# A change to a kernel

A Trainium2 kernel in Tile for eight cores. Each change is traced through the code before it is run; then its result is given, and at the end why.

## The inputs

From the reference program:

~~~python
D_MODEL = 1024
BATCH = 1
SEQ = 512
DEPTH = 2
N_MIXERS = 2
N_HEADS = 16
A_LATENT = 128
A_VHEAD = 64
IDX_HEADS = 8
IDX_DIM = 64
TOPK_MAX = 256
Q_BLOCK = 128
B_KV_HEADS = 2
B_HEAD_DIM = 64
WINDOW = 128
D_FF = ((8 * D_MODEL + 3 * 256 - 1) // (3 * 256)) * 256
REL_BUCKETS = 32
REL_MAX_DIST = 128
EPS = 1e-6
A_SIZES = [N_HEADS * A_LATENT, A_LATENT, IDX_HEADS * IDX_DIM, IDX_DIM, IDX_HEADS]
A_IN = sum(A_SIZES)
B_SIZES = [N_HEADS * B_HEAD_DIM, B_KV_HEADS * B_HEAD_DIM, B_KV_HEADS * B_HEAD_DIM]
B_IN = sum(B_SIZES)
N_A_LAYERS = (DEPTH + 1) // 2
N_B_LAYERS = DEPTH // 2
kernel_name = "hybrid_dsa_swa_sink_t5bias_swiglu"
_drawn_inputs = setup_float32
def setup_float32(seed: int = 0) -> dict:
    key = jax.random.key(0)
    ks = jax.random.split(key, 20)
    f = jnp.float32
    def w(k, shape, fan_in):
        return jax.random.normal(k, shape, f) * (fan_in ** -0.5)
    def gain(k, shape):
        return 1.0 + 0.02 * jax.random.normal(k, shape, f)
    return {
        "x": jax.random.normal(ks[0], (BATCH, SEQ, D_MODEL), f),
        "rel_bias": 0.5 * jax.random.normal(ks[1], (REL_BUCKETS, N_HEADS), f),
        "attn_norm": gain(ks[2], (DEPTH, D_MODEL)),
        "ffn_norm": gain(ks[3], (DEPTH, D_MODEL)),
        "final_norm": gain(ks[4], (D_MODEL,)),
        "a_w_in": w(ks[5], (N_A_LAYERS, D_MODEL, A_IN), D_MODEL),
        "a_latent_norm": gain(ks[6], (N_A_LAYERS, A_LATENT)),
        "a_w_uv": w(ks[7], (N_A_LAYERS, N_HEADS, A_LATENT, A_VHEAD), A_LATENT),
        "a_w_out": w(ks[8], (N_A_LAYERS, N_HEADS * A_VHEAD, D_MODEL), N_HEADS * A_VHEAD),
        "b_w_in": w(ks[9], (N_B_LAYERS, D_MODEL, B_IN), D_MODEL),
        "b_b_in": 0.02 * jax.random.normal(ks[10], (N_B_LAYERS, B_IN), f),
        "b_sinks": 0.5 * jax.random.normal(ks[11], (N_B_LAYERS, N_HEADS), f),
        "b_w_out": w(ks[12], (N_B_LAYERS, N_HEADS * B_HEAD_DIM, D_MODEL), N_HEADS * B_HEAD_DIM),
        "b_b_out": 0.02 * jax.random.normal(ks[13], (N_B_LAYERS, D_MODEL), f),
        "ffn_w_gate_up": w(ks[14], (DEPTH, D_MODEL, 2 * D_FF), D_MODEL),
        "ffn_w_down": w(ks[15], (DEPTH, D_FF, D_MODEL), D_FF),
    }
def setup_float32(seed=0):
    import zlib
    import numpy as np
    out = dict(_drawn_inputs(seed))
    spreads = {}
    factors = {'ffn_norm': 2.842,
     'final_norm': 8.289,
     'a_latent_norm': 6.796,
     'b_b_in': 21.914,
     'b_sinks': 31.51,
     'b_b_out': 18.451}
    for name, (base, spread) in spreads.items():
        noise = np.random.default_rng([zlib.crc32(name.encode()), seed]).standard_normal(out[name].shape)
        drawn = base * np.exp(spread * noise) if base else spread * noise
        out[name] = __import__('jax').numpy.asarray(drawn.astype(out[name].dtype))
    for name, factor in factors.items():
        out[name] = (out[name] * factor).astype(out[name].dtype)
    return out
def setup_inputs():
    return {k: jnp.asarray(v).astype(jnp.bfloat16) for k, v in setup_float32(0).items()}
~~~

## The kernel

This version passes the check below. Parts that the changes do not touch are left out, as marked.

~~~python
import ml_dtypes
import numpy as np
import concourse.bass as bass
from concourse import mybir
G8 = [list(range(8))]
BF = mybir.dt.bfloat16
F32 = mybir.dt.float32
AF = mybir.ActivationFunctionType
ALU = mybir.AluOpType
AX = mybir.AxisListType
NEG = -1e30
DFF_C = 352
EPS = 1e-6
ALL = ("core_a", "core_b", "hbm")
def input_shard_spec():
    return {
        "rel_bias": (None, ALL),
        "a_w_uv": (None, ALL, None, None),
        "a_w_out": (None, None, ALL),
        "b_sinks": (None, ALL),
        "b_w_out": (None, None, ALL),
        "ffn_w_down": (None, None, ALL),
    }
def _bucket(n):
    n = np.maximum(n, 0)
    nf = np.maximum(n, 16).astype(np.float32)
    large = 16 + (np.log(nf / np.float32(16)) / np.float32(np.log(8.0)) * np.float32(16)).astype(np.int32)
    large = np.minimum(large, 31)
    return np.where(n < 16, n, large)
# ... lines 30 to 61 left out
class Plan:
    LAT = 0.16
    def __init__(self, slots):
        self.eng = {}
        self.done = {}
        self.slots = {k: [0.0] * n for k, n in slots.items()}
        self.run_list = []
        self.fill = None
        self.slack = 0.05
    def add(self, gen, at=0.0, prio=None, first=None):
        self.run_list.append([gen, first, at, prio or (lambda: (0, 0))])
    def _start(self, rq):
# ... lines 74 to 94 left out
    def _step(self, item, token):
        try:
            item[1] = item[0].send(token)
            item[1]["at"] = item[2]
        except StopIteration:
            self.run_list.remove(item)
# ... lines 101 to 141 left out
def rq(eng, deps=(), alloc=(), held=None, free=(), sets=None, dma=0.0, alt=None, bias=None):
    return dict(eng=eng, deps=deps, alloc=list(alloc), held=[] if held is None else held, free=free, sets=sets, dma=dma, alt=alt, bias=bias or {})
def mm(n, cols=128):
    return n * max(0.035, 0.066 * cols / 128)
def act(cols):
    return (cols + 130) / 1200.0
def dve(cols):
    return (cols + 65) / 960.0
def kernel(tc, ins, outs):
    nc = tc.nc
    ins = {k: v[:] for k, v in ins.items()}
    pid = nc.partition_id()
    C = _consts()
# ... lines 155 to 159 left out
    line = nc.dram_tensor("bias_line", [2, 768], BF)
    with tc.sbuf_pool(name="w", bufs=1) as wp, tc.sbuf_pool(name="s", bufs=1) as sp, \
            tc.psum_pool(name="pbig", bufs=1) as pbig, tc.psum_pool(name="pfl", bufs=1) as pfl, tc.manual_schedule():
        def big(slot, shape, dt=F32):
            if isinstance(slot, tuple):
                slot = slot[1]
            return pbig.tile(shape, dt, name=f"big{slot}", tag=f"b{slot}")
        zf = sp.tile([128, 512], BF, name="zf")
        nc.vector.memset(zf[:], 0.0)
        flt = pfl.tile([128, 512], F32, name="flt")
        def keep_warm(n):
            for _ in range(n):
                nc.tensor.matmul(flt[:], lhsT=zf[:, 0:128], rhs=zf[:], start=True, stop=True)
        fpool = tc.sbuf_pool(name="f", bufs=1)
        fp = fpool.__enter__()
        nc.scalar.preload_act_table_set("natural_log_exp_and_others")
        kvh = pid // 4
        xrow = fp.tile([64, 1024], BF, name="xrow")
        xv = ins["x"][0].rearrange("(j r) d -> r j d", r=8)
        eyes = sp.tile([128, 384], BF, name="eyes")
        vec = fp.tile([16, 128], BF, name="vec")
        win = ins["a_w_in"][0].rearrange("(k p) f -> p k f", p=128)
        w_ki = fp.tile([128, 8, 72], BF, name="w_ki")
        w_qi = [fp.tile([128, 2, 640], BF, name=f"w_qi{c}") for c in range(4)]
        rbx = fp.tile([33, 2], BF, name="rbx")
        oh = fp.tile([33, 768], BF, name="oh")
        self_ = sp.tile([128, 144], F32, name="self")
        latg = fp.tile([64, 128], BF, name="latg")
        cm1 = sp.tile([128, 64], F32, name="cm1")
        cm2 = sp.tile([128, 128], F32, name="cm2")
        w_q = wp.tile([128, 8, 256], BF, name="w_q")
        def load_qi(e, c):
            e.dma_start(out=w_qi[c][:], in_=win[:, 2 * c:2 * c + 2, 2048:2688])
        nc.gpsimd.dma_start(out=vec[:], in_=ins["attn_norm"].rearrange("l (k p) -> (l k) p", p=128))
        nc.gpsimd.dma_start(out=rbx[0:32, :], in_=ins["rel_bias"])
        nc.gpsimd.dma_start(out=oh[:], in_=d_oh[:])
        nc.scalar.dma_start(out=eyes[:], in_=d_eyes[:])
        nc.scalar.dma_start(out=w_ki[:], in_=win[:, :, 2688:2760])
# ... lines 198 to 201 left out
        load_qi(nc.sync, 3)
        nc.gpsimd.dma_start(out=self_[:], in_=d_sel[:])
        nc.gpsimd.dma_start(out=latg[:], in_=ins["a_latent_norm"].to_broadcast([64, 128]))
        ident = eyes[:, 0:128]
        anti = eyes[:, 128:256]
        perm = eyes[:, 256:384]
        nc.vector.memset(rbx[32:33, :], NEG)
        ones = sp.tile([128, 128], BF, name="ones")
        nc.vector.memset(ones[:], 1.0 / 1024)
        epsc = sp.tile([128, 1], F32, name="epsc")
        nc.vector.memset(epsc[:], EPS)
        vec2 = sp.tile([5, 128], BF, name="vec2")
        w_uv = wp.tile([128, 2, 64], BF, name="w_uv")
        w_ao = wp.tile([128, 8, 128], BF, name="w_ao")
        w_bqk = wp.tile([128, 8, 256], BF, name="w_bqk")
        sinkb = sp.tile([128, 2], BF, name="sinkb")
        w_bo = wp.tile([128, 8, 128], BF, name="w_bo")
        w_gu = [wp.tile([128, 8, 2, 352], BF, name=f"w_gu{l}") for l in range(2)]
        w_dn = [[wp.tile([128, n, 128], BF, name=f"w_dn{l}_{f}") for f, n in enumerate((8, 8, 6))] for l in range(2)]
        bwin = ins["b_w_in"][0].rearrange("(k p) f -> p k f", p=128)
        kx = sp.tile([128, 8, 64], F32, name="kx")
        kvx = sp.tile([128, 4, 128], BF, name="kvx")
        kvtx = sp.tile([128, 8, 64], BF, name="kvtx")
        hx0 = sp.tile([128, 8, 8, 16], BF, name="hx0")
        hx1 = sp.tile([128, 8, 8, 48], BF, name="hx1")
        mx1 = sp.tile([128, 8, 64], BF, name="mx1")
        mx2 = sp.tile([128, 8, 128], BF, name="mx2")
        ovx = [[sp.tile([128, 8, 128], BF, name=f"ovx{b}") for b in range(4)]] * 2
        acx = [[[sp.tile([128, n, 128], BF, name=f"acx{b}_{f}") for f, n in enumerate((8, 8, 6))] for b in range(4)]] * 2
        agx = [[sp.tile([128, 8, 128], BF, name=f"agx{b}") for b in range(4)]] * 3
        ssx = [[sp.tile([8, 128], F32, name=f"ssx{s}_{b}") for b in range(4)] for s in range(3)]
        ox = [sp.tile([128, 8, 130], BF, name=f"ox{b}") for b in range(4)]
        outsx = [kx[:], kvx[:], kvtx[:], hx0[:], hx1[:], mx1[:], mx2[:]] + [t[:] for r in ovx[:1] + agx[:1] + ssx + [ox] for t in r] + [t[:] for r in acx[0] for t in r]
        NS = 7 + 8 + 24 + 12 + 12 + 4
        with tc.collective(replica_groups=G8, shared_outs=outsx, sems=NS) as cc:
            slot = [0]
            def send(dst, src, acq=None, **kw):
                s = cc.sems[slot[0]]
                slot[0] += 1
                inc = cc.remote_dma_broadcast_einops(dst, src, remote_sem=s, **kw)
                cc.wait_inc(s, inc, acquire=[dst if acq is None else acq])
            qbd = fp.tile([128, 3, 2, 4, 16], F32, name="qbd")
            nc.vector.memset(qbd[:], 0.0)
            selw = fp.tile([128, 3, 240], F32, name="selw")
            nc.vector.memset(selw[:], 0.0)
            nc.gpsimd.memset(vec2[:], 0.0)
            own = bass.ds(pid * 128, 128)
            nc.gpsimd.dma_start(out=vec2[0:2, :], in_=ins["ffn_norm"][:, own])
            nc.gpsimd.dma_start(out=vec2[2:3, :], in_=ins["attn_norm"][1:2, own])
            nc.gpsimd.dma_start(out=vec2[3:4, :], in_=ins["final_norm"][own].rearrange("(o p) -> o p", o=1))
            gfin = sp.tile([128, 128], BF, name="gfin")
            nc.gpsimd.dma_start(out=gfin[:], in_=ins["final_norm"][own].rearrange("(o p) -> o p", o=1).to_broadcast([128, 128]))
            bb = sp.tile([128, 256], BF, name="bb")
            for c, o, n in ((0, pid * 128, 128), (128, kvh * 64 + 1024, 64), (192, kvh * 64 + 1152, 64)):
                nc.gpsimd.dma_start(out=bb[:, c:c + n], in_=ins["b_b_in"][:, bass.ds(o, n)].to_broadcast([128, n]))
            nc.gpsimd.dma_start(out=vec2[4:5, :], in_=ins["b_b_out"][:, own])
            nc.gpsimd.dma_start(out=sinkb[:], in_=ins["b_sinks"].to_broadcast([128, 2]))
            keep_warm(7)
            gps = big(2, [128, 16], BF)
            nc.tensor.transpose(gps[:], vec[:], ident[0:16, 0:16])
            gA = sp.tile([128, 16], F32, name="gA")
            nc.vector.tensor_copy(gA[:], gps[:])
            xps = [big(i, [128, 4, 64], BF) for i in range(2)]
            for k in range(8):
                nc.tensor.transpose(xps[k // 4][:, k % 4, :], xrow[:, 128 * k:128 * k + 128], ident[0:64, 0:64])
            keep_warm(1)
            xg0 = fp.tile([128, 8, 64], F32, name="xg0")
            sq0 = fp.tile([128, 8, 64], BF, name="sq0")
            hh = fp.tile([128, 8, 64], BF, name="hh")
            hl = fp.tile([128, 8, 64], BF, name="hl")
            hv = [slice(0, 4), slice(4, 8)]
            for i in range(2):
                nc.scalar.activation(sq0[:, hv[i]], xps[i][:], AF.Square)
                nc.vector.tensor_tensor(out=xg0[:, hv[i]], in0=xps[i][:], in1=gA[:, hv[i]].unsqueeze(2).to_broadcast([128, 4, 64]), op=ALU.mult)
            rs0 = fp.tile([128, 64], F32, name="rs0")
            for i in range(2):
                nc.scalar.copy(hh[:, hv[i]], xg0[:, hv[i]])
                nc.vector.tensor_tensor(out=hl[:, hv[i]], in0=xg0[:, hv[i]], in1=hh[:, hv[i]], op=ALU.subtract)
            sm0 = big(2, [128, 512])
            ss0 = sm0[:, 0:64]
            for k in range(8):
                nc.tensor.matmul(ss0, lhsT=ones[:], rhs=sq0[:, k, :], start=(k == 0), stop=(k == 7))
            def rstd(out, mean):
                nc.scalar.activation(out, mean, AF.Ln, bias=epsc[0:mean.shape[0], 0:1])
                nc.scalar.activation(out, out, AF.Exp, scale=-0.5)
            rstd(rs0[:], ss0)
            kps = big(3, [72, 64])
            keep_warm(1)
            for i, h in enumerate((hh, hl)):
                for k in range(8):
                    nc.tensor.matmul(kps[:], lhsT=w_ki[:, k, :], rhs=h[:, k, :], start=(k == 0 and i == 0), stop=(k == 7 and i == 1))
            ki = fp.tile([128, 64], F32, name="ki")
            wT = fp.tile([8, 48], F32, name="wT")
            nc.vector.tensor_tensor(out=ki[0:64, :], in0=kps[0:64, :], in1=rs0[0:64, :], op=ALU.mult)
            gki = nc.vector.tensor_tensor(out=ki[64:128, :], in0=kps[0:64, :], in1=rs0[0:64, :], op=ALU.mult)
            send(kx[:], ki[:], repeat="R p f -> S p R f")
            h0 = fp.tile([128, 8, 64], BF, name="h0")
            gh0 = nc.vector.tensor_tensor(out=h0[:], in0=xg0[:], in1=rs0[:].unsqueeze(1).to_broadcast([128, 8, 64]), op=ALU.mult)
            h0a = fp.tile([128, 8, 16], BF, name="h0a")
            h0b = fp.tile([128, 8, 48], BF, name="h0b")
# ... lines 302 to 304 left out
            def after(dma, g):
                tc.add_manual_dep(dma.ins, g.ins.name, mybir.DependencyInfo(mybir.DependencyClass.Sync, mybir.DependencyReason.DATA), reason="order the loads")
            after(nc.sync.dma_start(out=w_q[:], in_=win[:, :, bass.ds(pid * 256, 256)]), gki)
            qps = [big(4, [128, 48])[:], big(2, [128, 48])[:], big(5, [128, 48])[:], big(6, [128, 48])[:]]
            for c in range(4):
# ... lines 310 to 314 left out
                if c == 2:
                    wps2 = big(3, [128, 3, 16])
                    nc.tensor.matmul(wps2[:].rearrange("p g t -> p (g t)"), lhsT=self_[0:8, 16:144], rhs=wT[:], start=True, stop=True)
                    wtmp = fp.tile([128, 3, 16], F32, name="wtmp")
                    nc.vector.tensor_tensor(out=wtmp[:], in0=wps2[:], in1=self_[:, 0:16].unsqueeze(1).to_broadcast([128, 3, 16]), op=ALU.mult)
                    nc.gpsimd.tensor_copy(selw[:, :, 112:128], wtmp[:])
                if c == 0:
                    keep_warm(1)
                    lsb = fp.tile([2, 768], BF, name="lsb")
# ... lines 324 to 331 left out
                    hk = sp.tile([128, 2, 2, 256], BF, name="hk")
# ... lines 333 to 336 left out
                    xo = sp.tile([128, 4, 128], BF, name="xo")
# ... lines 338 to 346 left out
            sc1 = sp.tile([128, 64], F32, name="sc1")
            sc2 = sp.tile([128, 128], F32, name="sc2")
            rw = [fp.tile([128, 128 * (g + 2)], F32, name=f"rw{g}") for g in range(3)]
            fin = [None, None]
            def dots(bk, g, c0, n, eng):
                dps = big(bk, [128, 512])
                nb = n // 128
                nc.tensor.matmul(dps[:, 0:n].rearrange("p (b r t) -> p b r t", r=8, t=16), lhsT=qbd[:, g].rearrange("p a j t -> p (a j t)"),
                                 rhs=kx[:].rearrange("p r (b t) -> p b r t", b=4)[:, c0 // 128:c0 // 128 + nb], start=True, stop=True)
                if eng:
                    nc.scalar.activation(rw[g][:, c0:c0 + n], dps[:, 0:n], AF.Relu)
                else:
                    nc.vector.tensor_scalar(out=rw[g][:, c0:c0 + n], in0=dps[:, 0:n], scalar1=0.0, scalar2=None, op0=ALU.max)
            def headsum(sps, gs, xs):
                last = (gs[-1], 3)
                for g in gs:
                    n = 32 * (g + 2)
                    for q in range(4):
                        x = 112 - 32 * q - 16 * xs[g]
                        nc.tensor.matmul(sps[:, 0:n], lhsT=selw[:, g, x:x + 128], rhs=rw[g][:, q * n:q * n + n], start=(g == gs[0] and q == 0), stop=((g, q) == last))
            def topk(key, sc, w, dst):
                cost = (w + 66) / 960.0
                wk = [sp.tile([128, w], F32, name=f"wk{key}{i}") for i in range(2)]
                srt = sp.tile([128, w], F32, name=f"srt{key}")
# ... lines 371 to 380 left out
                mg = [sp.tile([64, 128], F32, name=f"mg{key}{i}") for i in range(2)]
# ... lines 382 to 398 left out
                q2 = sp.tile([32, 128], F32, name=f"q2{key}")
# ... lines 400 to 403 left out
                th = sp.tile([128, 1], F32, name=f"thr{key}")
# ... lines 405 to 409 left out
                msk = sp.tile([128, w], BF, name=f"msk{key}")
# ... lines 411 to 416 left out
            csq = fp.tile([64, 128], F32, name="csq")
            css = fp.tile([64, 1], F32, name="css")
# ... lines 419 to 421 left out
            crs = fp.tile([64, 1], F32, name="crs")
            rstd(crs[:], css[:])
            nc.scalar.preload_act_table_set("exp_and_others")
            kv = fp.tile([64, 128], BF, name="kv")
# ... lines 426 to 428 left out
            headsum(sps1, (0,), {0: 0})
            nc.vector.tensor_tensor(out=sc1[:], in0=sps1[:], in1=cm1[:], op=ALU.add)
            tk1_rq = tk1.send(0.0)
            kvps = big(3, [128, 64], BF)
            nc.tensor.transpose(kvps[:], kv[:], ident[0:64, 0:64])
            kvt = fp.tile([128, 64], BF, name="kvt")
            gkv = nc.scalar.copy(kvt[:], kvps[:])
            send(kvtx[:], kvt[:], repeat="R p f -> S p R f")
            send(kvx[:], kv[:], repeat="R (b t) f -> S (R t) b f", sizes={"b": 4, "t": 16})
            dots(5, 2, 256, 256, 1)
            dots(6, 1, 0, 384, 1)
# ... lines 440 to 443 left out
            qT0 = sp.tile([128, 2, 128], BF, name="qT0")
# ... lines 445 to 447 left out
            for _ in range(14):
                tk1_rq = tk1.send(0.0)
            nc.gpsimd.tensor_tensor(out=h0b[:], in0=xg0[:, :, 16:64], in1=rs0[:, 16:64].unsqueeze(1).to_broadcast([128, 8, 48]), op=ALU.mult)
            send(hx1[:], h0b[:], repeat="R p k t -> S p R k t")
            kvT = sp.tile([128, 512], BF, name="kvT")
            kvT_v, kvtx_v = kvT[:].rearrange("p (b r t) -> p b r t", r=8, t=16), kvtx[:].rearrange("p r (b t) -> p b r t", b=4)
            nc.gpsimd.tensor_copy(kvT_v[:, 0:1], kvtx_v[:, 0:1])
            nc.gpsimd.tensor_copy(kvT_v[:, 1:4], kvtx_v[:, 1:4])
            ones32 = sp.tile([8, 128], F32, name="ones32")
            nc.gpsimd.memset(ones32[:], 1.0)
            mhalf = sp.tile([128, 1], F32, name="mhalf")
            nc.gpsimd.memset(mhalf[:], -0.5)
            id32 = sp.tile([128, 128], F32, name="id32")
            nc.gpsimd.tensor_copy(id32[:], ident)
            xT = [None] * 4
            fpool.__exit__(None, None, None)
            rpool = tc.sbuf_pool(name="r", bufs=4, reuse_waits="tile")
            rp = rpool.__enter__()
            rpool3 = tc.sbuf_pool(name="r3", bufs=3, reuse_waits="tile")
            rp3 = rpool3.__enter__()
            qB, vB = {}, {}
            id8 = sp.tile([128, 128], BF, name="id8")
            nc.gpsimd.tensor_scalar(out=id8[:], in0=ident, scalar1=0.125, scalar2=None, op0=ALU.mult)
            nc.vector.tensor_tensor(out=sc2[:], in0=sps2[:], in1=cm2[:], op=ALU.add)
            P = Plan({"big": 7})
            credit = [0.0]
            def fill(gap):
                credit[0] += max(gap, 0.0) * 0.58 / 0.263
                n = int(min(credit[0], gap / 0.28))
                credit[0] -= n
                keep_warm(n)
            P.fill = fill
            inflight = [gkv]
            def gated(out, in_, after=None):
                dma = nc.sync.dma_start(out=out, in_=in_)
                lag = 3 if len(inflight) < 17 else 2
                g = inflight[-lag] if len(inflight) >= lag else inflight[0]
                if after is None:
                    g = gkv
                else:
                    inflight.append(dma)
                tc.add_manual_dep(dma.ins, g.ins.name, mybir.DependencyInfo(mybir.DependencyClass.Sync, mybir.DependencyReason.DATA), reason="pace the weight loads")
            def loads():
                def ffn_parts(l):
                    gv = ins["ffn_w_gate_up"][l].rearrange("(k p) f -> p k f", p=128)
                    for j in range(2):
                        for k in range(0, 8, 2):
                            yield w_gu[l][:, k:k + 2, j, :], gv[:, k:k + 2, bass.ds(pid * 352 + j * 2816, 352)]
                    dv = ins["ffn_w_down"][l].rearrange("(r f) d -> f r d", r=8)
                    for j in range(2):
                        for c in range(0, 8, 4):
                            yield w_dn[l][j][:, c:c + 4], dv[128 * j:128 * j + 128, c:c + 4]
                    rest = ins["ffn_w_down"][l].rearrange("(r f) d -> r f d", r=8)[:, 256:352, :].rearrange("r (c t) d -> r t c d", t=16)
                    for r in range(8):
                        yield w_dn[l][2][16 * r:16 * r + 16], rest[r]
                yield rq({"SP": 0.1})
                parts = [(w_uv[:], ins["a_w_uv"][0].rearrange("h r d -> r h d"))]
                parts += [(w_ao[:, c:c + 4], ins["a_w_out"][0].rearrange("(k p) d -> p k d", p=128)[:, c:c + 4]) for c in (0, 4)]
                parts += list(ffn_parts(0))
                for k in range(0, 8, 4):
                    parts += [(w_bqk[:, k:k + 4, 0:128], bwin[:, k:k + 4, bass.ds(pid * 128, 128)]),
                              (w_bqk[:, k:k + 4, 128:192], bwin[:, k:k + 4, bass.ds(kvh * 64 + 1024, 64)]),
                              (w_bqk[:, k:k + 4, 192:256], bwin[:, k:k + 4, bass.ds(kvh * 64 + 1152, 64)])]
                parts += [(w_bo[:, c:c + 4], ins["b_w_out"][0].rearrange("(k p) d -> p k d", p=128)[:, c:c + 4]) for c in (0, 4)]
                parts += list(ffn_parts(1))
                for o, i in parts:
                    gated(o, i, 1)
            gB = sp.tile([128, 5], F32, name="gB")
            def small_gains():
                h = []
                t = yield rq({"PE": 0.1}, [2.0], alloc=["big"], held=h)
                ps = big(h[0], [128, 8], BF)
                nc.tensor.transpose(ps[:, 0:5], vec2[:], ident[0:5, 0:5])
                yield rq({"DVE": 0.2}, [t], free=[h], sets="gN")
                nc.vector.tensor_copy(gB[:], ps[:, 0:5])
            def either(n, deps, **kw):
                return rq({}, deps, alt={"ACT": act(n), "DVE": dve(n)}, bias={"DVE": 0.0}, **kw)
            def copy(r, out, in_):
                (nc.scalar.copy if r["pick"] == "ACT" else nc.vector.tensor_copy)(out, in_)
            def spread_out(stage, b, ov, t):
                t = yield rq({"Pool": 0.1}, [t], dma=0.73)
                send(ovx[stage][b][:], ov[:], repeat="R p t -> S p R t")
                w = (w_ao, w_bo)[stage]
                h = []
                t = yield rq({"PE": mm(8 + (stage == 0))}, [t], alloc=["big"], held=h)
                ps = big(h[0], [128, 384])
                for c in range(8):
                    nc.tensor.matmul(ps[:, 0:128], lhsT=w[:, c, :], rhs=ovx[stage][b][:, c, :], start=(c == 0), stop=(c == 7 and stage == 1))
                if stage == 0:
                    nc.tensor.matmul(ps[:, 0:128], lhsT=xo[:, b, :], rhs=perm, start=False, stop=True)
                return ps, h, t
            def residual(stage, b, ps, h, t):
                x = sp.tile([128, 128], F32, name=f"x{stage}_{b}")
                if stage == 0:
                    r = either(128, [t])
                    t = yield r
                    copy(r, x[:], ps[:, 0:128])
                elif stage == 2:
                    t = yield rq({"DVE": 0.2}, [t, "gN"])
                    nc.vector.scalar_tensor_tensor(out=x[:], in0=ps[:, 0:128], scalar=gB[:, 4:5], in1=xT[b][:], op0=ALU.add, op1=ALU.add)
                else:
                    t = yield rq({"DVE": 0.2}, [t])
                    nc.vector.tensor_tensor(out=x[:], in0=ps[:, 0:128], in1=xT[b][:], op=ALU.add)
                xT[b] = x
                g = gB[:, (0, 2, 1)[stage]:(0, 2, 1)[stage] + 1]
                xg = rp.tile([128, 128], BF, name="xg", tag="xg")
                r = rq({}, [t, "gN"], alt={"ACT": 0.3, "DVE": 0.2, "Pool": 0.38})
                tx = yield r
                if r["pick"] == "ACT":
                    nc.scalar.activation(xg[:], x[:], AF.Copy, scale=g)
                else:
                    (nc.vector if r["pick"] == "DVE" else nc.gpsimd).tensor_scalar(out=xg[:], in0=x[:], scalar1=g, scalar2=None, op0=ALU.mult)
                tx = yield rq({"Pool": 0.1}, [tx], dma=0.73)
                send(agx[stage][b][:], xg[:], repeat="R p t -> S p R t")
                sq = rp.tile([128, 128], BF, name="sq", tag="sq")
                r = rq({}, [t], alt={"ACT": 0.2, "DVE": 0.2})
                t = yield r
                if r["pick"] == "ACT":
                    nc.scalar.activation(sq[:], x[:], AF.Square)
                else:
                    nc.vector.tensor_tensor(out=sq[:], in0=x[:], in1=x[:], op=ALU.mult)
                t = yield rq({"PE": mm(1)}, [t])
                nc.tensor.matmul(ps[0:1, 128:256], lhsT=ones[:, 0:1], rhs=sq[:], start=True, stop=True)
                st = rp.tile([1, 128], F32, name="st", tag="st")
# ... lines 572 to 577 left out
            def inv_rms_col(stage, b, at, ts, by=1.0):
                ts = yield rq({"PE": 0.1}, [ts])
                nc.tensor.matmul(at, lhsT=ssx[stage][b][:], rhs=ones32[:, 0:1], start=True, stop=True)
                ts = yield rq({"DVE": 0.08}, [ts])
                rs = rp.tile([128, 1], F32, name="rs", tag="rs")
                nc.vector.tensor_scalar(out=rs[:], in0=at, scalar1=EPS, scalar2=by, op0=ALU.add, op1=ALU.mult)
                ts = yield rq({"Pool": 0.58}, [ts])
                nc.gpsimd.tensor_tensor(out=rs[:], in0=rs[:], in1=mhalf[:], op=ALU.pow)
                return rs, ts
            def softmax(lg, cols, t, cs):
                nm = rp.tile([128, 2], F32, name="nm", tag="nm")
                sm = rp.tile([128, 2], F32, name="sm_", tag="sm_")
                rc = rp.tile([128, 2], F32, name="rc", tag="rc")
                pr = [rp3.tile([128, 520], BF, name=f"pr{h}", tag=f"pr{h}") for h in range(2)]
                dg = [rp3.tile([128, 128], BF, name=f"dg{h}", tag=f"dg{h}") for h in range(2)]
                pt = [rp3.tile([128, 4, 128], BF, name=f"pt{h}", tag=f"pt{h}") for h in range(2)]
# ... lines 594 to 620 left out
            def spread(ap):
                return ap.rearrange("p (x t r) -> p x r t", r=8, t=16)
            def attn_a(b):
                nk = b + 1
                n = 128 * nk
                t, qT = 0.0, qT0
                if b:
                    hq = []
                    t = yield rq({"PE": mm(16)}, [2.5 * b], alloc=["big"], held=hq)
                    qp = big(hq[0], [128, 2, 128])
                    for h in range(2):
                        for k in range(8):
                            nc.tensor.matmul(qp[:, h, :].rearrange("p (r t) -> p r t", r=8), lhsT=w_q[:, k, 128 * h:128 * h + 128],
                                             rhs=hx1[:, :, k, 16 * b - 16:16 * b], start=(k == 0), stop=(k == 7))
                    t = yield rq({"ACT": act(256)}, [t], free=[hq])
                    qT = sp.tile([128, 2, 128], BF, name=f"qT{b}")
                    nc.scalar.mul(qT[:], qp[:], 128.0 ** -0.5)
                hl_ = []
                tl = [0, 0]
                lg = []
                lo = max(0, n - 256)
                tl[0] = yield rq({"PE": mm(2, n) + mm(1, 256)}, [t, "hank"] + ([f"mask{min(b, 2)}"] if b else []), alloc=["big", "big"], held=hl_)
                for h in range(2):
                    if h:
                        tl[1] = yield rq({"PE": mm(2, n) + mm(1, 256)}, [])
                    lg.append(big(hl_[h], [128, 512]))
                    nc.tensor.matmul(lg[h][:, 0:n], lhsT=qT[:, h, :], rhs=kvT[:, 0:n], start=True, stop=False)
                    nc.tensor.matmul(lg[h][:, lo:n].rearrange("p (x r t) -> p x r t", r=8, t=16), lhsT=anti, rhs=spread(hank[0][:, h, 256 - (n - lo):256]), start=False, stop=b == 0)
                    if b > 0:
                        m = mx1[:, 0:8:2, :] if b == 1 else mx2[:, b - 2:8:2, 0:32 * nk]
                        nc.tensor.matmul(lg[h][:, 0:n].rearrange("p (x s) -> p x s", x=4), lhsT=ident, rhs=m, start=False, stop=True)
                pt, tv = yield from softmax(lg, slice(0, n), tl, [128 * j for j in range(nk)])
                oT = [rp3.tile([128, 128], BF, name=f"oT{h}", tag=f"oT{h}") for h in range(2)]
                to = [0, 0]
                for h in range(2):
                    t = yield rq({"PE": mm(nk)}, [tv[h]])
                    for j in range(nk):
                        nc.tensor.matmul(lg[h][:, 0:128], lhsT=kvx[:, j, :], rhs=pt[h][:, j], start=(j == 0), stop=(j == nk - 1))
                    r = either(128, [t])
                    to[h] = yield r
                    copy(r, oT[h][:], lg[h][:, 0:128])
                t = yield rq({"PE": mm(2)}, to)
                for h in range(2):
                    nc.tensor.matmul(lg[0][64 * h:64 * h + 64, 256:384], lhsT=w_uv[:, h, :], rhs=oT[h][:], start=True, stop=True)
                r = either(128, [t], free=[hl_])
                t = yield r
                ov = rp3.tile([128, 128], BF, name="ov", tag="ov")
                copy(r, ov[:], lg[0][:, 256:384])
                return (yield from spread_out(0, b, ov, t))
            def ffn(l, b, t, ts):
                ag = agx[2 * l][b]
                hg = []
                tg = yield rq({"PE": mm(8, 352)}, [t], alloc=["big", "big"], held=hg)
                pg, pu = [big(hg[i], [128, 512]) for i in range(2)]
                for k in range(8):
                    nc.tensor.matmul(pg[:, 0:352], lhsT=ag[:, k, :], rhs=w_gu[l][:, k, 0, :], start=(k == 0), stop=(k == 7))
                rh, ts = yield from inv_rms_col(2 * l, b, pg[:, 511:512], ts, 4.0)
                ts = yield rq({"DVE": 0.08}, [ts])
                c = rp.tile([128, 1], F32, name="c", tag="c")
                nc.vector.scalar_tensor_tensor(out=c[:], in0=rh[:], scalar=2.0, in1=rh[:], op0=ALU.mult, op1=ALU.mult)
                tg = yield rq({"ACT": act(352)}, [tg, ts])
                th = rp3.tile([128, 352], F32, name="th", tag="th")
                nc.scalar.activation(th[:], pg[:, 0:352], AF.Tanh, scale=rh[:, 0:1])
                tu = [0, 0]
                cut = (0, 256, 352)
                for i in range(2):
                    tu[i] = yield rq({"PE": mm(8, cut[i + 1] - cut[i])}, [])
                    for k in range(8):
                        nc.tensor.matmul(pu[:, cut[i]:cut[i + 1]], lhsT=ag[:, k, :], rhs=w_gu[l][:, k, 1, cut[i]:cut[i + 1]], start=(k == 0), stop=(k == 7))
                    if i == 0:
                        tg = yield rq({"DVE": dve(352)}, [tg])
                        nc.vector.scalar_tensor_tensor(out=th[:], in0=th[:], scalar=1.0, in1=pg[:, 0:352], op0=ALU.add, op1=ALU.mult)
                hb = rp3.tile([128, 352], BF, name="hb", tag="hb")
                ac = rp3.tile([128, 3, 128], BF, name="ac", tag="ac")
                tf = [0, 0, 0]
                for i, fs in enumerate(((0, 1), (2,))):
                    a, e = cut[i], cut[i + 1]
                    q = min(e - a, 128)
                    t = yield rq({"DVE": dve(e - a)}, [tg, tu[i]])
                    nc.vector.scalar_tensor_tensor(out=hb[:, a:e], in0=th[:, a:e], scalar=c[:, 0:1], in1=pu[:, a:e], op0=ALU.mult, op1=ALU.mult)
                    t = yield rq({"PE": mm(len(fs))}, [t])
                    for f in fs:
                        nc.tensor.matmul(pg[0:q, 128 * f:128 * f + 128], lhsT=hb[:, 128 * f:128 * f + q], rhs=ident, start=True, stop=True)
                    r = either(128 * len(fs), [t], free=[hg] if i else [])
                    t = yield r
                    copy(r, ac[0:q, fs[0]:fs[-1] + 1].rearrange("p f t -> p (f t)"), pg[0:q, 128 * fs[0]:128 * fs[-1] + 128])
                    for f in fs:
                        tf[f] = yield rq({"Pool": 0.1}, [t], dma=0.73 * q / 128)
                        if f < 2:
                            send(acx[l][b][f][:], ac[:, f, :], repeat="R p t -> S p R t")
                        else:
                            send(acx[l][b][f][:], ac[0:96, f, :], repeat="R (c t) f -> S (R t) c f", sizes={"c": 6, "t": 16})
                h = []
                for f in range(3):
                    n = 8 if f < 2 else 6
                    t = yield rq({"PE": mm(n) + (0.27 if l and f == 0 else 0)}, [tf[f]], alloc=[] if f else ["big"], held=h)
                    if f == 0:
                        y = big(h[0], [128, 384])
                        if l:
                            nc.tensor.matmul(y[:, 0:128], lhsT=xT[b][:], rhs=id32[:], start=True, stop=False)
                    for c in range(n):
                        hid, w = acx[l][b][f][:, c, :], w_dn[l][f][:, c, :]
                        nc.tensor.matmul(y[:, 0:128], lhsT=hid if l else w, rhs=w if l else hid, start=(l == 0 and f == 0 and c == 0), stop=(f == 2 and c == n - 1))
                return y, h, t
            def attn_b(b, t, ts):
                ag = agx[1][b]
                hq = []
                t = yield rq({"PE": mm(16)}, [t], alloc=["big"], held=hq)
                qp = big(hq[0], [128, 512])
                for k in range(8):
                    nc.tensor.matmul(qp[:, 0:256], lhsT=ag[:, k, :], rhs=w_bqk[:, k, :], start=(k == 0), stop=(k == 7))
                rs, ts = yield from inv_rms_col(1, b, qp[:, 511:512], ts)
                t = yield rq({"DVE": dve(256)}, [t, ts], sets=f"kv{b}")
                vB[b] = sp.tile([128, 256], BF, name=f"vB{b}")
                nc.vector.scalar_tensor_tensor(out=vB[b][:], in0=qp[:, 0:256], scalar=rs[:, 0:1], in1=bb[:], op0=ALU.mult, op1=ALU.add)
                t = yield rq({"PE": mm(3) + 0.1}, [t])
                nc.tensor.matmul(qp[:, 256:384], lhsT=vB[b][:, 0:128], rhs=id8[:], start=True, stop=True)
                for h in range(2):
                    nc.tensor.matmul(qp[64 * h:64 * h + 64, 384:512], lhsT=vB[b][:, 128:192], rhs=ident, start=True, stop=True)
                qB[b] = sp.tile([128, 256], BF, name=f"qB{b}")
                r = either(256, [t], free=[hq], sets=f"k{b}")
                t1 = yield r
                copy(r, qB[b][:], qp[:, 256:512])
                kbs = [b] if b == 0 else [b - 1, b]
                o0 = 256 - 128 * len(kbs)
                hl_ = []
                lg = []
                tl = [0, 0]
                for h in range(2):
                    tl[h] = yield rq({"PE": mm(2 * len(kbs)) + 0.03}, [t1] + ([f"k{b - 1}"] if b else []), alloc=[] if h else ["big", "big"], held=hl_)
                    lg.append(big(hl_[h], [128, 512]))
                    for kb in kbs:
                        c0 = 128 * (kb - b + 1)
                        nc.tensor.matmul(lg[h][:, c0:c0 + 128], lhsT=qB[b][64 * h:64 * h + 64, 0:128], rhs=qB[kb][64 * h:64 * h + 64, 128:256], start=True, stop=False)
                        nc.tensor.matmul(lg[h][:, c0:c0 + 128].rearrange("p (x r t) -> p x r t", r=8, t=16), lhsT=anti, rhs=spread(hank[1][:, h, c0:c0 + 128]), start=False, stop=True)
                    nc.tensor.matmul(lg[h][:, 256:257], lhsT=ident, rhs=sinkb[:, h:h + 1], start=True, stop=True)
                pt, tv = yield from softmax(lg, slice(o0, 257), tl, [128 * (kb - b + 1) for kb in kbs])
                t = yield rq({"PE": mm(2 * len(kbs))}, tv + [])
                for h in range(2):
                    for i, kb in enumerate(kbs):
                        nc.tensor.matmul(lg[0][64 * h:64 * h + 64, 384:512], lhsT=vB[kb][:, 192:256], rhs=pt[h][:, i], start=(i == 0), stop=(i == len(kbs) - 1))
                r = either(128, [t], free=[hl_])
                t = yield r
                ov = rp3.tile([128, 128], BF, name="ov", tag="ov")
                copy(r, ov[:], lg[0][:, 384:512])
                return (yield from spread_out(1, b, ov, t))
            def final(b, ps, h, t):
                orow = rp.tile([128, 130], BF, name="orow", tag="orow")
                sq = rp.tile([128, 128], BF, name="sq", tag="sq")
                ms = rp.tile([128, 1], F32, name="ms", tag="ms")
                t1 = yield rq({"ACT": 0.3}, [t])
                nc.scalar.activation(sq[:], ps[:, 0:128], AF.Square, scale=1.0 / 32, accum_out=ms[:])
                t2 = yield rq({"DVE": 0.2}, [t], free=[h])
                nc.vector.tensor_tensor(out=orow[:, 0:128], in0=ps[:, 0:128], in1=gfin[:], op=ALU.mult)
                t1 = yield rq({"DVE": 0.14}, [t1])
                nc.vector.tensor_copy(orow[:, 128:129], ms[:])
                nc.vector.tensor_tensor(out=orow[:, 129:130], in0=ms[:], in1=orow[:, 128:129], op=ALU.subtract)
                t = yield rq({"Pool": 0.1}, [t1, t2], dma=0.74)
                send(ox[b][:], orow[:], repeat="R p f -> S p R f")
                t = yield rq({"DVE": 0.25}, [t])
                rs = rp.tile([128, 1], F32, name="rs", tag="rs")
                nc.vector.tensor_reduce(out=rs[:], in_=ox[b][:, :, 128:130], axis=AX.XY, op=ALU.add)
                t = yield rq({"Pool": 0.5}, [t])
                nc.gpsimd.tensor_scalar(out=rs[:], in0=rs[:], scalar1=EPS, scalar2=None, op0=ALU.add)
                nc.gpsimd.tensor_tensor(out=rs[:], in0=rs[:], in1=mhalf[:], op=ALU.pow)
                ob = rp3.tile([128, 8, 128], BF, name="ob", tag="ob")
                t1 = yield rq({"ACT": act(384)}, [t])
                nc.scalar.activation(ob[:, 0:3], ox[b][:, 0:3, 0:128], AF.Copy, scale=rs[:, 0:1])
                t2 = yield rq({"DVE": dve(640) / 2 + 0.05}, [t])
                nc.vector.tensor_scalar(out=ob[:, 3:8], in0=ox[b][:, 3:8, 0:128], scalar1=rs[:, 0:1], scalar2=None, op0=ALU.mult)
                yield rq({"SP": 0.1}, [t1, t2])
                nc.sync.dma_start(out=outs[0][0, 128 * b:128 * b + 128, :].rearrange("(t r) d -> r t d", r=8), in_=ob[:].rearrange("p r f -> p (r f)"))
            stage = [0] * 4
            def chain(b):
                y = yield from attn_a(b)
                stage[b] = 1
                tt = yield from residual(0, b, *y)
                stage[b] = 2
                y = yield from ffn(0, b, *tt)
                stage[b] = 3
                tt = yield from residual(1, b, *y)
                stage[b] = 4
                y = yield from attn_b(b, *tt)
                stage[b] = 5
                tt = yield from residual(2, b, *y)
                stage[b] = 6
                y = yield from ffn(1, b, *tt)
                stage[b] = 7
                yield from final(b, *y)
            def rank(b):
                return lambda: (stage[b] // 2, b)
            P.done["hank"] = 0.0
            P.eng["DVE"] = 0.2
            P.add(loads())
            P.add(tk1, prio=lambda: (-2, 0), first=tk1_rq)
            P.add(tk2, prio=lambda: (-1, 0))
            P.add(small_gains())
            for b in range(4):
                P.add(chain(b), prio=rank(b))
            P.go()
            rpool3.__exit__(None, None, None)
            rpool.__exit__(None, None, None)
~~~

## The check

Each version is built for the chip and then run in the instruction-level simulator with its race detector on. The run must end, and the outputs must be finite and agree with the reference within bounds. A version can fail by a data race, a semaphore race, a deadlock, NaN or inf, wrong values, a read of memory that it has not written, or a refusal by the build. The simulator fills memory that was never written with NaN and refuses most reads of bytes that still belong to an earlier tile. Tile gives a tile its slot at its first write; tiles of one tag take their slots in the order in which the code first writes them, while other ready work may be reordered; a deadlock over slots is found when the kernel is built.

## Change 1, to the kernel above

~~~diff
--- before.py
+++ after.py
@@ -217,7 +217,8 @@
         sinkb = sp.tile([128, 2], BF, name="sinkb")
         w_bo = wp.tile([128, 8, 128], BF, name="w_bo")
         w_gu = [wp.tile([128, 8, 2, 352], BF, name=f"w_gu{l}") for l in range(2)]
-        w_dn = [[wp.tile([128, n, 128], BF, name=f"w_dn{l}_{f}") for f, n in enumerate((8, 8, 6))] for l in range(2)]
+        w_dn = [wp.tile([128, 8, 256], BF, name=f"w_dn{l}") for l in range(2)]
+        w_dr = [wp.tile([128, 768], BF, name=f"w_dr{l}") for l in range(2)]
         bwin = ins["b_w_in"][0].rearrange("(k p) f -> p k f", p=128)
         kx = sp.tile([128, 8, 64], F32, name="kx")
         kvx = sp.tile([128, 4, 128], BF, name="kvx")
@@ -230,7 +231,7 @@
         acx = [[[sp.tile([128, n, 128], BF, name=f"acx{b}_{f}") for f, n in enumerate((8, 8, 6))] for b in range(4)]] * 2
         agx = [[sp.tile([128, 8, 128], BF, name=f"agx{b}") for b in range(4)]] * 3
         ssx = [[sp.tile([8, 128], F32, name=f"ssx{s}_{b}") for b in range(4)] for s in range(3)]
-        ox = [sp.tile([128, 8, 130], BF, name=f"ox{b}") for b in range(4)]
+        ox = [sp.tile([128, 8, 129], BF, name=f"ox{b}") for b in range(4)]
         outsx = [kx[:], kvx[:], kvtx[:], hx0[:], hx1[:], mx1[:], mx2[:]] + [t[:] for r in ovx[:1] + agx[:1] + ssx + [ox] for t in r] + [t[:] for r in acx[0] for t in r]
         NS = 7 + 8 + 24 + 12 + 12 + 4
         with tc.collective(replica_groups=G8, shared_outs=outsx, sems=NS) as cc:
@@ -493,13 +494,10 @@
                     for j in range(2):
                         for k in range(0, 8, 2):
                             yield w_gu[l][:, k:k + 2, j, :], gv[:, k:k + 2, bass.ds(pid * 352 + j * 2816, 352)]
-                    dv = ins["ffn_w_down"][l].rearrange("(r f) d -> f r d", r=8)
-                    for j in range(2):
-                        for c in range(0, 8, 4):
-                            yield w_dn[l][j][:, c:c + 4], dv[128 * j:128 * j + 128, c:c + 4]
-                    rest = ins["ffn_w_down"][l].rearrange("(r f) d -> r f d", r=8)[:, 256:352, :].rearrange("r (c t) d -> r t c d", t=16)
-                    for r in range(8):
-                        yield w_dn[l][2][16 * r:16 * r + 16], rest[r]
+                    dv = ins["ffn_w_down"][l].rearrange("(r f) d -> r f d", r=8)
+                    for c in range(0, 8, 2):
+                        yield w_dn[l][:, c:c + 2], dv[c:c + 2, 0:256].rearrange("r (p j) d -> p r (j d)", j=2)
+                    yield w_dr[l][:], dv[:, 256:352].rearrange("r (t c) d -> r t (c d)", c=6)
                 yield rq({"SP": 0.1})
                 parts = [(w_uv[:], ins["a_w_uv"][0].rearrange("h r d -> r h d"))]
                 parts += [(w_ao[:, c:c + 4], ins["a_w_out"][0].rearrange("(k p) d -> p k d", p=128)[:, c:c + 4]) for c in (0, 4)]
@@ -681,6 +679,11 @@
                 tg = yield rq({"ACT": act(352)}, [tg, ts])
                 th = rp3.tile([128, 352], F32, name="th", tag="th")
                 nc.scalar.activation(th[:], pg[:, 0:352], AF.Tanh, scale=rh[:, 0:1])
+                tanhs[0] -= 1
+                if not tanhs[0]:
+                    yield rq({"ACT": 1.3}, [])
+                    nc.scalar.preload_act_table_set("natural_log_exp_and_others")
+                    lnexp.append(1)
                 tu = [0, 0]
                 cut = (0, 256, 352)
                 for i in range(2):
@@ -700,7 +703,7 @@
                     nc.vector.scalar_tensor_tensor(out=hb[:, a:e], in0=th[:, a:e], scalar=c[:, 0:1], in1=pu[:, a:e], op0=ALU.mult, op1=ALU.mult)
                     t = yield rq({"PE": mm(len(fs))}, [t])
                     for f in fs:
-                        nc.tensor.matmul(pg[0:q, 128 * f:128 * f + 128], lhsT=hb[:, 128 * f:128 * f + q], rhs=ident, start=True, stop=True)
+                        nc.tensor.matmul(pg[0:q, 128 * f:128 * f + 128], lhsT=hb[:, 256:352] if f == 2 else hb[:, f:256:2], rhs=ident, start=True, stop=True)
                     r = either(128 * len(fs), [t], free=[hg] if i else [])
                     t = yield r
                     copy(r, ac[0:q, fs[0]:fs[-1] + 1].rearrange("p f t -> p (f t)"), pg[0:q, 128 * fs[0]:128 * fs[-1] + 128])
@@ -709,7 +712,7 @@
                         if f < 2:
                             send(acx[l][b][f][:], ac[:, f, :], repeat="R p t -> S p R t")
                         else:
-                            send(acx[l][b][f][:], ac[0:96, f, :], repeat="R (c t) f -> S (R t) c f", sizes={"c": 6, "t": 16})
+                            send(acx[l][b][f][:], ac[0:96, f, :], repeat="R (t c) f -> S (R t) c f", sizes={"c": 6, "t": 16})
                 h = []
                 for f in range(3):
                     n = 8 if f < 2 else 6
@@ -719,7 +722,7 @@
                         if l:
                             nc.tensor.matmul(y[:, 0:128], lhsT=xT[b][:], rhs=id32[:], start=True, stop=False)
                     for c in range(n):
-                        hid, w = acx[l][b][f][:, c, :], w_dn[l][f][:, c, :]
+                        hid, w = acx[l][b][f][:, c, :], w_dr[l][:, 128 * c:128 * c + 128] if f == 2 else w_dn[l][:, c, 128 * f:128 * f + 128]
                         nc.tensor.matmul(y[:, 0:128], lhsT=hid if l else w, rhs=w if l else hid, start=(l == 0 and f == 0 and c == 0), stop=(f == 2 and c == n - 1))
                 return y, h, t
             def attn_b(b, t, ts):
@@ -765,24 +768,24 @@
                 copy(r, ov[:], lg[0][:, 384:512])
                 return (yield from spread_out(1, b, ov, t))
             def final(b, ps, h, t):
-                orow = rp.tile([128, 130], BF, name="orow", tag="orow")
+                orow = rp.tile([128, 129], BF, name="orow", tag="orow")
                 sq = rp.tile([128, 128], BF, name="sq", tag="sq")
-                ms = rp.tile([128, 1], F32, name="ms", tag="ms")
                 t1 = yield rq({"ACT": 0.3}, [t])
-                nc.scalar.activation(sq[:], ps[:, 0:128], AF.Square, scale=1.0 / 32, accum_out=ms[:])
+                nc.scalar.activation(sq[:], ps[:, 0:128], AF.Square, scale=1.0 / 32, accum_out=orow[:, 128:129])
                 t2 = yield rq({"DVE": 0.2}, [t], free=[h])
                 nc.vector.tensor_tensor(out=orow[:, 0:128], in0=ps[:, 0:128], in1=gfin[:], op=ALU.mult)
-                t1 = yield rq({"DVE": 0.14}, [t1])
-                nc.vector.tensor_copy(orow[:, 128:129], ms[:])
-                nc.vector.tensor_tensor(out=orow[:, 129:130], in0=ms[:], in1=orow[:, 128:129], op=ALU.subtract)
                 t = yield rq({"Pool": 0.1}, [t1, t2], dma=0.74)
                 send(ox[b][:], orow[:], repeat="R p f -> S p R f")
-                t = yield rq({"DVE": 0.25}, [t])
                 rs = rp.tile([128, 1], F32, name="rs", tag="rs")
-                nc.vector.tensor_reduce(out=rs[:], in_=ox[b][:, :, 128:130], axis=AX.XY, op=ALU.add)
-                t = yield rq({"Pool": 0.5}, [t])
-                nc.gpsimd.tensor_scalar(out=rs[:], in0=rs[:], scalar1=EPS, scalar2=None, op0=ALU.add)
-                nc.gpsimd.tensor_tensor(out=rs[:], in0=rs[:], in1=mhalf[:], op=ALU.pow)
+                t = yield rq({"DVE": 0.15}, [t])
+                nc.vector.tensor_reduce(out=rs[:], in_=ox[b][:, :, 128:129], axis=AX.XY, op=ALU.add)
+                if lnexp:
+                    t = yield rq({"ACT": 0.25}, [t])
+                    rstd(rs[:], rs[:])
+                else:
+                    nc.vector.tensor_scalar(out=rs[:], in0=rs[:], scalar1=EPS, scalar2=None, op0=ALU.add)
+                    t = yield rq({"Pool": 0.58}, [t])
+                    nc.gpsimd.tensor_tensor(out=rs[:], in0=rs[:], in1=mhalf[:], op=ALU.pow)
                 ob = rp3.tile([128, 8, 128], BF, name="ob", tag="ob")
                 t1 = yield rq({"ACT": act(384)}, [t])
                 nc.scalar.activation(ob[:, 0:3], ox[b][:, 0:3, 0:128], AF.Copy, scale=rs[:, 0:1])
@@ -791,6 +794,7 @@
                 yield rq({"SP": 0.1}, [t1, t2])
                 nc.sync.dma_start(out=outs[0][0, 128 * b:128 * b + 128, :].rearrange("(t r) d -> r t d", r=8), in_=ob[:].rearrange("p r f -> p (r f)"))
             stage = [0] * 4
+            tanhs, lnexp = [8], []
             def chain(b):
                 y = yield from attn_a(b)
                 stage[b] = 1
~~~

### Trace

1. The hunks, in order.
 - `w_dn` becomes one tile [128, 8, 256] per layer, plus `w_dr` [128, 768]; pool `w`, bufs 1.
 - `ox[b]` goes from 130 to 129 columns; it is a shared receive buffer.
 - The down-weight loads are rewritten: 4 + 1 DMAs per layer instead of 4 + 8.
 - `ffn` gains the `tanhs` countdown and a table preload on ScalarE.
 - The transposing matmul reads `hb[:, f:256:2]` for f < 2.
 - The f = 2 send changes from `(c t)` to `(t c)`.
 - The down matmul picks `w_dr` for f = 2.
 - `final` drops `ms`, accumulates into `orow[:, 128:129]` (BF), and gains an Ln/Exp branch.
 - `tanhs, lnexp = [8], []` is defined before `chain`.

2. Space. Old down weights take (8 + 8 + 6)·128·2 = 5632 B per layer. New ones take 8·256·2 + 768·2 = 4096 + 1536 = 5632 B. `ox` shrinks by 16 B per tile, and tag `ms` disappears. Nothing grows.

3. First load. `ffn_w_down` is sharded on its last axis, so d = 1024/8 = 128, and D_FF = 2816 = 8·352. `dv[c:c + 2, 0:256].rearrange("r (p j) d -> p r (j d)", j=2)` has shape [128, 2, 256], as does `w_dn[l][:, c:c + 2]`. The j step is 128 elements and d has step 1 with count 128, so (j d) merges into one run. For c = 0, 2, 4, 6 all eight r are covered. Result: `w_dn[p, r, 128j + d]` = W[352r + 2p + j, d].

4. Second load. `dv[:, 256:352].rearrange("r (t c) d -> r t (c d)", c=6)` is [8, 16, 768], while `w_dr[l][:]` is [128, 768]. Is the shape difference refused? The element order is identical, 8·16 = 128 rows of 768. The output store in `final` pairs an [8, 16, 1024] DRAM view with a [128, 1024] SBUF view in the same manner, and that line is accepted by the same `dma_start`. The SBUF side has its partitions in dim 0 alone, which is what the Trainium skill's SBUF page asks. Result: `w_dr[16r + t, 128c + d]` = W[352r + 256 + 6t + c, d].

5. Hidden order, f < 2. `hb[:, 0:256]` is written by the DVE at i = 0. The matmul with `hb[:, f:256:2]` as lhsT takes columns f, f + 2, …, up to 254 + f: 128 columns, so `pg[0:128, 128f:…]` partition p holds feature 2p + f. A column step of 2 within the free dimension is legal for the stationary operand. The send puts it at `acx[p, R, t]`. The down matmul pairs that with `w_dn[l][:, c, 128f:128f + 128]`, row 352c + 2p + f. They agree for f = 0 and f = 1.

6. Hidden order, f = 2. `hb[:, 256:352]` gives 96 output partitions, q = min(96, 128) = 96. The send splits partition p = 6t + c and places it at partition 16R + t, column c. For p = 0 that is t 0, c 0; for p = 50, t 8, c 2; for p = 95, t 15, c 5. `w_dr[16R + t, 128c:]` is feature 256 + 6t + c of core R. They agree. Does the source pattern step partitions oddly? Source order t, c, f is partition order 0 to 95 with uniform steps, and the destination takes its 16 partitions from its leading dim with c and f along the row. The byte count, 96·128·2, is unchanged.

7. Load ordering and sends. The writer of `w_dr` is the `gated` DMA in `parts`; readers are the PE matmuls, whose wait Tile derives from the tile. Would emission order let a matmul be traced before the load? The loads generator yields once and then emits all parts, ahead of any `ffn` down matmul, which sits behind many requests. The dropped DMAs only shorten `inflight`; index -2 or -3 still names an earlier DMA or `gkv`, so no cycle. The number of `send` calls is unchanged, so `NS` still matches.

8. Countdown. `ffn` runs for l = 0, 1 and b = 0..3: 8 Tanh emissions. After the first, `tanhs` is 7; after the fourth, 4; after the eighth, 0. The preload follows the eighth. Can an ACT function outside the new set come later? Each ffn(1, b) follows attn_b(b), so every softmax is already emitted. What remains is copy, Square, Ln, Exp and Copy. The set `natural_log_exp_and_others` has both exp and ln on the Trainium skill's ScalarE page, and the opening of the kernel already runs Square, copy, Ln and Exp under it.

9. Guard. `lnexp.append(1)` runs after the preload is traced, so a `final` that sees it true traces its Ln later on the same in-order engine. A `final` that sees it empty takes the Pool `pow` path, with EPS added on DVE first. `rstd(rs[:], rs[:])` computes Ln(x + EPS) with `epsc[0:128]`, then Exp(-0.5·): the same inverse root. `rs` is written by `tensor_reduce` before either branch. The names are bound before `P.go()`.

10. `orow`. ACT writes column 128 by `accum_out`, DVE writes 0:128; together they cover all 129 before the send, which waits on both. The send delivers 258 B rows at 2-byte-aligned offsets; the skill's SBUF page reports exact DMA at element alignment.

11. Is a BF accumulator output refused? The ScalarE tables page says that the results are added in fp32 in the engine's accumulator and that bf16 or fp32 operands work; only the final value is rounded. A builder check on this operand is not visible in the printed code, so it stays the residual risk. Precision: each of eight partial means carries at most 2^-9 relative error, so `rs` is off by at most about 0.1 %, below the bf16 step of the output. The reduction reads [128, 8, 1] into F32, so the cross-core sum keeps fp32.

12. Weighing. Feature permutations agree on both sides, storage is fully written, and the table switch comes after the last Tanh. The riskiest new access is `accum_out=orow[:, 128:129]`, closed numerically by the fp32 accumulator, with a builder refusal as the main alternative. The forecast is a pass.

Verdict before the run: it passes the check (chance of passing: 77 in 100).

### Result

The version was refused by the build.

~~~text
ValueError: Not accumulating in float32! This might be a precision bug. Fix or silence `with nc.allow_low_precision(reason=...):`
~~~

## Trying a fix

As the message puts it, the build here refuses an accumulation that is not in float32, unless `nc.allow_low_precision` silences it; the message names no line. The change moved `accum_out` of the Square activation in `final` from the F32 tile `ms` to `orow[:, 128:129]`, a slice of a BF tile. Step 11 raised this refusal as a residual risk but argued from the engine's fp32 accumulator; the builder judges the operand's dtype. The other reduction in `final`, `tensor_reduce` over `ox[b][:, :, 128:129]`, writes `rs`, which is F32, and the kernel before the change already reduced BF columns that way, so it needs nothing. A repair can give the accumulator an F32 destination and round once afterwards. Making `orow` and `ox` F32 would enlarge the payload, so `ms` returns with one copy into column 128; the 129-column layout stays.

~~~diff
--- before.py
+++ after.py
@@ -770,9 +770,12 @@
             def final(b, ps, h, t):
                 orow = rp.tile([128, 129], BF, name="orow", tag="orow")
+                ms = rp.tile([128, 1], F32, name="ms", tag="ms")
                 sq = rp.tile([128, 128], BF, name="sq", tag="sq")
                 t1 = yield rq({"ACT": 0.3}, [t])
-                nc.scalar.activation(sq[:], ps[:, 0:128], AF.Square, scale=1.0 / 32, accum_out=orow[:, 128:129])
+                nc.scalar.activation(sq[:], ps[:, 0:128], AF.Square, scale=1.0 / 32, accum_out=ms[:])
                 t2 = yield rq({"DVE": 0.2}, [t], free=[h])
                 nc.vector.tensor_tensor(out=orow[:, 0:128], in0=ps[:, 0:128], in1=gfin[:], op=ALU.mult)
+                t1 = yield rq({"DVE": 0.08}, [t1])
+                nc.vector.tensor_copy(orow[:, 128:129], ms[:])
                 t = yield rq({"Pool": 0.1}, [t1, t2], dma=0.74)
                 send(ox[b][:], orow[:], repeat="R p f -> S p R f")
~~~

The activation again accumulates into F32 `ms`, and a plain copy rounds it to BF, as the original kernel did, so the refusal should vanish. Tag `ms` takes back the four small slots that fitted before, and all 129 columns are written before the send. What remains is what the refusal hid: the [8, 16, 768] load into `w_dr`, the 258-byte send, the table switch, and a statistic carried in one bf16 part. Each looks sound, so a pass is likely. Chance of passing: 83 in 100.

The patched version passed the check.

The run confirms that an F32 accumulator target followed by one copy passes the build and the check; the patched version was not run on a chip. The patch cures the fault for the check. It gives up the direct accumulation into `orow` and brings back a tile and a DVE copy, which the send has to wait for. The 129-column layout stays, and the rest of the change passes with it, though no hunk was tested alone.

## Why change 1 failed

By default the builder judges an activation's accumulation by the dtype of the `accum_out` operand it writes. The rule comes from the refusal itself, and the patch bears it out: column 128 is still bf16 when it is sent, but the rounding now happens in a `tensor_copy`, which accumulates nothing.

Before the change, the F32 tile `ms` met this rule. The remainder sent in column 129 served the precision, not the build. It is still gone in the patched version, and the passing run shows that one rounded column stays within the bounds.

On a chip. The build refuses this version, so no program exists and nothing reaches a chip.

The trace in hindsight. Step 11 went wrong. It asked "Is a BF accumulator output refused?", answered with the fp32 accumulator inside the engine and an error estimate, and left the builder's rule as "the residual risk". Step 12 then ranked the refusal below a pass.

Neither argument bears on a build check, which can look at the dtype of the written operand. That the instruction works with bf16 or fp32 operands does not settle what the builder allows.

The printed text gave the lead. The check lists "a refusal by the build" among the ways a version fails, and the diff replaces `accum_out=ms[:]`, with `ms` in F32, by a column of a BF tile.

The estimate in step 11 is also too low by a factor of two. bf16 keeps 8 significant bits, so rounding to nearest errs by up to 2^-8, and `rs` by up to about 0.2 % (half of 2^-8). That is still below the bf16 step of the output, but it answers only whether values would agree. The patched version keeps this single rounding and passes.

The layout steps 3 to 6 hold on recount, and so do the eight Tanh emissions of step 8.

To carry over. When a change moves an activation's `accum_out` target from an F32 tile to a bf16 one, settle the dtype rule before weighing the error: by default the builder refuses an activation's `accum_out` that is not float32, however small the rounding. Accumulate into an F32 tile and round in a separate copy.
